# A change to a kernel

A Trainium2 kernel in raw Bass. Each change is traced through the code before it is run; then its result is given, and at the end why.

## The inputs

From the reference program:

~~~python
D_MODEL = 1024
BATCH = 1
SEQ = 256
DEPTH = 2
N_HEADS = 16
HEAD_DIM = D_MODEL // N_HEADS
D_FF = 4 * D_MODEL
N_A_LAYERS = DEPTH // 2
N_B_LAYERS = DEPTH - N_A_LAYERS
MOBA_BLOCK = 256
MOBA_TOPK = 3
MOBA_Q_CHUNK = 16
FOX_Q_BLOCK = 128
RMS_EPS = 1e-6
NEG_INF = -1e30
DEPTH_2 = 1
EXPAND = 2
D_MIX = EXPAND * D_MODEL
D_SSD = D_MIX // 2
D_MLA = D_MIX - D_SSD
SSD_HEAD_DIM = 64
SSD_HEADS = D_SSD // SSD_HEAD_DIM
SSD_GROUPS = 2
SSD_HPG = SSD_HEADS // SSD_GROUPS
SSD_STATE = 128
CONV_WIDTH = 4
CHUNK = 128
MLA_HEADS = 8
QK_NOPE = 64
QK_ROPE = 32
QK_DIM = QK_NOPE + QK_ROPE
V_HEAD = D_MLA // MLA_HEADS
Q_LORA = 384
KV_LORA = 256
ROPE_THETA = 10000.0
Q_BLOCK = 128
D_FF_2 = 2816
N_MOD = 9
EPS = 1e-6
D_CONV = D_SSD + 2 * SSD_GROUPS * SSD_STATE
IN_WIDTHS = (D_SSD, D_SSD, SSD_GROUPS * SSD_STATE, SSD_GROUPS * SSD_STATE,
             SSD_HEADS, Q_LORA, KV_LORA, QK_ROPE)
D_IN_PROJ = sum(IN_WIDTHS)
IN_SPLITS = tuple(int(v) for v in np.cumsum(IN_WIDTHS)[:-1])
def setup_inputs(seed=0):
    out = dict(first_inputs(seed))
    for name, value in second_inputs(seed + 1).items():
        if name != "x":
            out[name + "_2"] = value
    return out
def setup_inputs(seed=0):
    import zlib
    import numpy as np
    out = dict(_drawn_inputs(seed))
    spreads = {}
    factors = {'attn_norm': 8.0,
     'kv_norm': 8.0,
     'mlp_norm': 3.275,
     'final_norm': 2.708,
     'conv_b_2': 7.442,
     'd_skip_2': 7.442,
     'ssd_norm_w_2': 3.302,
     'q_norm_w_2': 8.0,
     'kv_norm_w_2': 3.142,
     'mla_norm_w_2': 3.257,
     'norm_ffn2_2': 3.438}
    for name, (base, spread) in spreads.items():
        noise = np.random.default_rng([zlib.crc32(name.encode()), seed]).standard_normal(out[name].shape)
        drawn = base * np.exp(spread * noise) if base else spread * noise
        out[name] = __import__('jax').numpy.asarray(drawn.astype(out[name].dtype))
    for name, factor in factors.items():
        out[name] = (out[name] * factor).astype(out[name].dtype)
    return out
~~~

## The kernel

This version passes the check below. Parts that the changes do not touch are left out, as marked.

~~~python
import itertools
from contextlib import ExitStack
import numpy as np
import concourse.bass as bass
from concourse import mybir
ALU = mybir.AluOpType
ACT = mybir.ActivationFunctionType
AX_X = mybir.AxisListType.X
F32 = mybir.dt.float32
F32R = mybir.dt.float32r
I32 = mybir.dt.int32
U32 = mybir.dt.uint32
P = 128
S = 256
TT = S // P
D = 1024
CT = D // P
# ... lines 18 to 21 left out
HM = 8
# ... lines 23 to 25 left out
VH = 128
# ... lines 27 to 32 left out
TAILW = 16 + QL + KVL + ROPE
DT0, CQ0, CKV0, KR0 = 0, 16, 16 + QL, 16 + QL + KVL
UNIT = 2048
AW = UNIT // CT
RING = 3
# ... lines 38 to 44 left out
N_MLP = 2 * F1 // AW
# ... lines 46 to 48 left out
U_FFN1 = U_MLP1 + N_MLP
N_FFN = 3 * F2 // AW
U_TAIL = U_FFN1 + N_FFN
# ... lines 52 to 54 left out
U_Z = U_TAIL + 14
U_OUT = U_Z + 4
U_FFN2 = U_OUT + 8
U_END = U_FFN2 + N_FFN
CH1 = F1 // AW
CH2 = F2 // AW
CHUNK0 = {"mlp0": 0, "mlp1": CH1, "ffn1": 2 * CH1, "ffn2": 2 * CH1 + CH2}
MLP_BODY = 3
FFN_BODY = 2
X_BANK = [4, 5, 6, 4, 5, 4]
STAGES = ["attn0", "o0", "mlp0", "kv", "q", "o1", "mlp1", "ffn1", "mix", "lat", "mla", "ssd", "ffn2"]
PAIRS = {s: 3 if s == "lat" else 4 for s in STAGES}
PAIR0 = {s: sum(PAIRS[r] for r in STAGES[:i]) for i, s in enumerate(STAGES)}
TR_STAGES = [s for s in STAGES if s not in ("q", "o0", "o1")]
TR0 = {s: sum(PAIRS[r] for r in TR_STAGES[:i]) for i, s in enumerate(TR_STAGES)}
# ... lines 70 to 75 stand in the diff
PART = {"ffn1": 0, "mix": 1, "ffn2": 2, "out": 3}
ROWS_A = [("attn_norm", 16), ("mlp_norm", 16), ("kv_norm", 8), ("norm_ffn1_2", 8), ("norm_mix_2", 8),
          ("norm_ffn2_2", 8), ("ssd_norm_w_2", 8), ("mla_norm_w_2", 8), ("q_norm_w_2", 3), ("kv_norm_w_2", 2),
# ... lines 79 to 88 left out
def build(nc, t_in, out):
    g = t_in
    with ExitStack() as ctx:
        def sb(name, shape, dt=F32):
            return ctx.enter_context(nc.sbuf_tensor(name, shape, dt))
        def sem(name):
            return ctx.enter_context(nc.semaphore(name))
        raw = sb("raw", [P, RING, UNIT])
        whi = sb("whi", [P, RING, UNIT], F32R)
        wlo = sb("wlo", [P, RING, UNIT], F32R)
        x = sb("x", [P, TT, D])
        xn = sb("xn", [P, TT, D])
        ah = sb("ah", [P, CT, S], F32R)
        al = sb("al", [P, CT, S], F32R)
# ... lines 103 to 138 left out
        ps = ctx.enter_context(nc.psum_tensor("ps", [P, 8, 512], F32))
# ... lines 140 to 168 left out
        tmp2 = wflat[:, 1024:2048].rearrange("p (b n) -> p b n", b=2)
# ... lines 170 to 179 left out
        w_landed = [sem(f"w_landed{r}") for r in range(RING)]
        w_hi = sem("w_hi")
        w_lo = sem("w_lo")
        w_used = sem("w_used")
# ... lines 184 to 201 left out
        x_part = sem("x_part")
# ... lines 203 to 209 left out
        xn_act = sem("xn_act")
        xn_dve = sem("xn_dve")
# ... lines 212 to 218 stand in the diff
        qk_copied = sem("qk_copied")
        tok_copied = sem("tok_copied")
# ... lines 221 to 236 left out
        h_sq = sem("h_sq")
# ... lines 238 to 319 left out
        def slot(n):
            return n % RING
        def w_view(buf, s, kn, n):
            return buf[:, s, 0:kn * n].rearrange("p (c n) -> p c n", c=kn)
        def bank(b, n=512):
# ... lines 325 to 353 left out
        def load_rows(eng, tbl, names, row0):
            for name, k in names:
                v = g[name]
                src = {1: lambda: v.rearrange("(r n) -> r n", n=P),
# ... lines 358 to 360 left out
                eng.dma_start(rows[row0[name]:row0[name] + k, tbl, :], src).then_inc(landed_, 16)
        block = ctx.enter_context(nc.Block())
        @block.sync
        def _(sp):
            for t in range(TT):
                sp.dma_start(x[:, t], g["x"][0, t * P:(t + 1) * P, :]).then_inc(x_landed[t], 16)
            def load(n, s, src, land=None):
                kn, w = src.shape[1], src.shape[2]
                if not isinstance(n, int) or n >= RING:
                    sp.wait_ge(w_lo, n - RING + 1)
                sp.dma_start(w_view(raw, s, kn, w), src).then_inc(w_landed[s], 16)
# ... lines 372 to 411 left out
            def attention(n0, wq, wk, k0, wv, v0):
                for m, u in enumerate(QK_POS):
# ... lines 414 to 416 left out
                    if n0 + u == 0:
                        sp.dma_start(w_view(raw, 0, CT, AW)[:, 0:4], w[:, 0:4, col:col + AW]).then_inc(first_landed, 16)
                        sp.dma_start(w_view(raw, 0, CT, AW)[:, 4:8], w[:, 4:8, col:col + AW]).then_inc(w_landed[0], 16)
# ... lines 420 to 462 left out
            def link(ins):
                n[0] += 1
                ins.then_inc(pstep, 1)
                pool.wait_ge(pstep, n[0])
# ... lines 467 to 507 left out
        def _(act):
            A = nc.scalar
            done = [0]
            def split(n, s, size=UNIT):
                act.wait_ge(w_landed[s], landed(n, s))
                if not isinstance(n, int) or n >= RING:
                    act.wait_ge(w_used, used(n))
                A.activation(whi[:, s, 0:size], raw[:, s, 0:size], ACT.Copy).then_inc(w_hi, 1)
            def landed(n, s):
                if isinstance(n, int):
                    return 16 * (n // RING + 1)
                b, i = n
                return i * 32 + 16 * (b // RING + 1)
            def used(n):
                if isinstance(n, int):
                    return n - RING + 1
                b, i = n
                return i * 6 + (b - RING + 1)
            def splits(upto):
# ... lines 527 to 532 stand in the diff
                        act.wait_ge(x_landed[t], 16)
                    else:
                        act.wait_ge(x_ready, 2 * (j - 1) + t + 1)
                    A.activation(xn[:, t], x[:, t], ACT.Square, accum_out=sums[:, t:t + 1]).then_inc(sq_done, 1)
            def gained(stage_name, dst, gain, shift=None, npairs=4, bank_of=TBANK, ntiles=CT, first=0):
                for j in range(first, npairs):
                    act.wait_ge(tr_done, TR0[stage_name] + j + 1)
                    if stage_name == "q":
                        act.wait_ge(in_ready, PAIR0["kv"] + j + 1)
                    n = min(2, ntiles - 2 * j)
                    for q in range(n):
                        c = 2 * j + q
                        n0 = P if stage_name == "mix" and j == 0 else 0
                        src = ps[:, bank_of[j], q * S + n0:(q + 1) * S]
                        if shift is None:
                            ins = A.activation(dst[:, c], src, ACT.Copy, scale=gain(c))
                        else:
                            if j >= 2 and q == 0:
# ... lines 551 to 556 stand in the diff
                A.activation(xn[:, 1], x[:, 1], ACT.Copy, scale=newt[:, 2, 1:2]).then_inc(xn1_done, 1)
            def gate_copy(k, factor):
                act.wait_ge(gate_ps, k + 1)
                A.activation(gB[:], banks(0, D), ACT.Copy, scale=factor).then_inc(gate_done, 1)
            def part_squares(b, t):
                for v in range(2):
                    cols = slice(512 * v, 512 * v + 512)
                    act.wait_ge(x_part, 4 * b + 2 * t + v + 1)
                    ins = A.activation(fscr[:, 2 * t + v] if b == 0 else xn[:, t, cols], x[:, t, cols], ACT.Square, scale=D ** -0.5,
                                       accum_out=sums[:, 2 * t + v:2 * t + v + 1])
                    if b == 0:
                        act.wait_ge(xg_part, 2 * t + v + 1)
                        ins = A.activation(fscr[:, 4 + 2 * t + v], xn[:, t, cols], ACT.Square, scale=D ** -0.5,
# ... lines 570 to 582 left out
            def part_square(b, t, v):
                cols = slice(512 * v, 512 * v + 512)
                act.wait_ge(x_part, 4 * b + 2 * t + v + 1)
                return A.activation(xn[:, t, cols], x[:, t, cols], ACT.Square, scale=D ** -0.5,
                                    accum_out=sums[:, 2 * t + v:2 * t + v + 1])
            def part_norm(b, ahead=None):
                root_table()
                for t in range(TT):
# ... lines 591 to 600 left out
                    A.activation(xn[:, t, cols], (xn if b == 0 else x)[:, t, cols], ACT.Copy,
                                 scale=newt[:, 2, t:t + 1]).then_inc(xn_act, 1)
            def plain(h0, j, dst):
                act.wait_ge(pv_done, h0 + 4 * (j + 1))
                A.activation(dst.rearrange("p c n -> p (c n)"), bank(4 + j % 2), ACT.Copy).then_inc(in_hi, 1)
# ... lines 606 to 614 left out
            def p_copy(hg, h):
# ... lines 616 to 618 left out
                A.activation(pt[:, h % 2], bank(2 + h % 2, SEG), ACT.Copy).then_inc(p_copied, 1)
            def w_copy(hg, h):
# ... lines 621 to 623 left out
                A.activation(pt4[:, h % 4], bank(2 + h % 2, SEG), ACT.Copy).then_inc(p_copied, 1)
# ... lines 625 to 630 left out
            def conv_tap0(u):
                act.wait_ge(w_used, U_X[u] + 1)
# ... lines 633 to 643 left out
            def kv_copy(half):
                act.wait_ge(w_used, U_KV[half] + 1)
                src = banks(0, 768).rearrange("p (h n) -> p h n", h=4)
                A.activation(ktok[:, 0].rearrange("p (h n) -> p h n", h=HM)[:, 4 * half:4 * half + 4, 0:NOPE],
                             src[:, :, 0:NOPE], ACT.Copy)
                A.activation(vm[:, 0].rearrange("p (h n) -> p h n", h=HM)[:, 4 * half:4 * half + 4],
                             src[:, :, NOPE:192], ACT.Copy).then_inc(mq_tok, 1)
# ... lines 651 to 667 left out
            def tok_copy(idx, b0, dst):
                act.wait_ge(w_used, TOK_END[idx])
                act.wait_ge(r_ready, idx + 1)
                A.activation(dst, banks(b0, dst.shape[1]), ACT.Copy, scale=newt[:, 2, 0:1]).then_inc(tok_copied, 1)
            def chunk(cs, used_units, b, silu, buf):
                cs1 = cs + 1
                act.wait_ge(w_used, used_units)
                if not isinstance(cs, int) or cs > 0:
                    act.wait_ge(h_sq, cs)
                    act.wait_ge(h_hi, cs)
                if silu:
                    A.activation(hr, bank(b), ACT.Silu).then_inc(gated, 1)
                    act.wait_ge(h_sq, cs1)
                    A.activation(hh[:, buf].rearrange("p c n -> p (c n)"), hs, ACT.Copy).then_inc(h_hi, 1)
# ... lines 682 to 697 left out
            def swiglu(n0, c0):
                def body(i):
                    for j in range(FFN_BODY):
# ... lines 701 to 703 left out
                        used = n0 + 3 * (FFN_BODY * i + j) + 1 if isinstance(i, int) and i else up_end(n0, i, j, 3, FFN_BODY)
# ... lines 705 to 729 left out
            A.activation(whi[:, 0, 0:1024], raw[:, 0, 0:1024], ACT.Copy).then_inc(first_hi, 1)
            gained("attn0", ah, col(vA, COL_A, "attn_norm"), first=2)
            act.wait_ge(w_landed[0], 16)
            A.activation(whi[:, 0, 1024:UNIT], raw[:, 0, 1024:UNIT], ACT.Copy).then_inc(w_hi, 1)
# ... lines 734 to 749 left out
            A.activation(wfh[:], wf[:], ACT.Copy).then_inc(wf_hi, 1)
# ... lines 751 to 758 left out
            gained("q", bh, col(vA, COL_A, "attn_norm", CT))
# ... lines 760 to 766 left out
            gained("mlp1", ah, col(vA, COL_A, "mlp_norm", CT), bank_of=O_BANK)
            square(3)
            mlp(U_MLP1, CHUNK0["mlp1"])
            splits(U_FFN1)
            part_norm(PART["ffn1"])
# ... lines 772 to 778 stand in the diff
            part_norm(PART["mix"], mod(1))
            gained("mix", ah, *mod(1))
            splits(U_TAIL + 5)
            act.wait_ge(w_used, TOK_END[2])
            A.activation(tail[:, 0], banks(0, TAILW), ACT.Copy).then_inc(tail_act, 1)
            act.wait_ge(tail_act, 1)
            act.wait_ge(tail_dve, 1)
            for t in range(TT):
                A.activation(xn[:, t, 0:QL], tail[:, t, CQ0:CQ0 + QL], ACT.Square, accum_out=sums[:, t:t + 1])
                ins = A.activation(xn[:, t, QL:QL + KVL], tail[:, t, CKV0:CKV0 + KVL], ACT.Square,
# ... lines 789 to 807 left out
            act.wait_ge(w_used, U_UQ + 2)
            A.activation(qtok[:, 0], banks(0, 768), ACT.Copy).then_inc(mq_tok, 1)
# ... lines 810 to 825 left out
            A.activation(xs[:, 0], banks(0, D), ACT.Copy).then_inc(xs_tok, 1)
            conv_silu(5)
            splits(U_Z + 3)
            act.wait_ge(w_used, U_Z + 2)
# ... lines 830 to 845 left out
            A.activation(rowc[0:H], rowf[0:H], ACT.Copy).then_inc(crow_hi, 1)
            act.wait_ge(r_ready, 3)
            A.activation(xn[:, 1], xn[:, 1], ACT.Copy, scale=newt[:, 2, 1:2]).then_inc(mla_act, 1)
            act.wait_ge(ac_done, 1)
            for h in range(H):
# ... lines 851 to 856 left out
                if 1 <= h <= 4:
                    gained("mla", bh, col(vA, COL_A, "mla_norm_w_2"), first=h - 1, npairs=h, bank_of=MLA_BANK)
# ... lines 859 to 861 left out
            for t in range(TT):
                act.wait_ge(y_ready, t + 1)
                for gr in range(2):
                    ins = A.activation(xn[:, t, 512 * gr:512 * gr + 512], xs[:, t, 512 * gr:512 * gr + 512],
                                       ACT.Square, accum_out=sums[:, 2 * t + gr:2 * t + gr + 1])
                ins.then_inc(ssd_sq, 1)
            splits(U_OUT + 4)
            gained("ssd", ah, col(vA, COL_A, "ssd_norm_w_2"))
# ... lines 870 to 876 stand in the diff
            for t in range(TT):
                part_squares(PART["out"], t)
                root(PART["out"], t)
            act.wait_ge(r_part, 2 * PART["out"] + 2)
            act.wait_ge(pre_out, 1)
            A.activation(x[:, 1, 0:512], hr, ACT.Copy, scale=newt[:, 2, 1:2]).then_inc(out_act, 1)
# ... lines 883 to 885 left out
        def _(dve):
            V = nc.vector
            n = [0]
            done = [0]
            def link(ins):
                n[0] += 1
                ins.then_inc(dstep, 1)
                dve.wait_ge(dstep, n[0])
            def split(u, s, size=UNIT):
                if isinstance(u, int):
                    dve.wait_ge(w_hi, u + 1)
                else:
                    dve.wait_ge(w_hi, u[1] * 6 + (u[0] + 1))
                V.tensor_tensor(wlo[:, s, 0:size], raw[:, s, 0:size], whi[:, s, 0:size].bitcast(F32),
                                ALU.subtract).then_inc(w_lo, 1)
            def splits(upto):
# ... lines 902 to 907 stand in the diff
                link(V.tensor_scalar(m, sums[:, 0:cols], 1.0 / width, EPS, ALU.mult, ALU.add))
                link(V.tensor_scalar(guess.bitcast(U32), m.bitcast(U32), 1, None, ALU.logical_shift_right))
                link(V.tensor_scalar(y.bitcast(I32), guess.bitcast(I32), -1.0, float(0x5F3759DF), ALU.mult, ALU.add))
                for step in range(3):
# ... lines 912 to 914 left out
                    if step < 2 or ready is None:
                        link(ins)
                if ready is not None:
# ... lines 918 to 930 left out
            def norm(j):
                dve.wait_ge(sq_done, 2 * j + 2)
                r = rstd(2, D, r_ready)
                V.tensor_scalar(xn[:, 0], x[:, 0], r[:, 0:1], None, ALU.mult).then_inc(xn_done, 1)
            def flat(a):
# ... lines 936 to 941 stand in the diff
                    elif shift is None:
                        for q in range(min(2, ntiles - 2 * j)):
                            c = 2 * j + q
                            src = ps[:, bank_of[j], q * S:(q + 1) * S]
                            ins = V.scalar_tensor_tensor(lo[:, c], src, gain(c), hi[:, c].bitcast(F32),
                                                         ALU.mult, ALU.subtract)
                    else:
                        link(V.tensor_copy(flat(hi[:, 2 * j:2 * j + 2]), tmp2[:, j % 2]))
# ... lines 950 to 955 stand in the diff
                link(V.tensor_copy(ah[:, 0:2, tt], v))
                return V.tensor_tensor(al[:, 0:2, tt], v, ah[:, 0:2, tt].bitcast(F32), ALU.subtract)
            def plain(stage_name, j, hi, lo):
                dve.wait_ge(in_hi, PAIR0[stage_name] + j + 1)
                V.tensor_tensor(flat(lo), bank(4 + j % 2), flat(hi).bitcast(F32), ALU.subtract).then_inc(in_ready, 1)
            def qk_copy(n0, m):
                dve.wait_ge(w_used, n0 + QK_POS[m] + 1)
# ... lines 963 to 967 left out
            def tok_copy(idx, b0, dst):
                dve.wait_ge(w_used, TOK_END[idx])
# ... lines 970 to 977 left out
            def o_part(h0, lo, hi):
                dve.wait_ge(exped, h0 + hi)
                link(V.reciprocal(rinv[:, :, lo:hi], rs[:, :, lo:hi]))
                dve.wait_ge(pv_done, h0 + hi)
                half, n = lo // (HM // 2), (hi - lo) * VH
                src = lambda t: ps[:, 7, t * VH:t * VH + VH] if hi == HM else ps[:, 6 - 2 * half + t, 0:n]
# ... lines 984 to 1044 left out
            def residual_wait(idx, t):
                if t == 0:
                    dve.wait_ge(half_done, HALF0[idx] + 1)
                else:
                    dve.wait_ge(w_used, RES_END[idx])
            def part_wait(idx, t, v):
                if t == TT - 1 and v == 1:
                    dve.wait_ge(w_used, RES_END[idx])
                else:
                    dve.wait_ge(half_done, HALF0[idx] + 2 * t + v + 1)
            def residual(idx):
                for t in range(TT):
                    for v, done_ in ((0, x_half), (1, x_ready)):
                        if t == 0:
                            dve.wait_ge(half_done, HALF0[idx] + v + 1)
                        else:
                            dve.wait_ge(w_used, RES_END[idx] - 1 + v)
# ... lines 1062 to 1085 left out
            def part_rstd(b, t):
                m, y, r, half = newt[:, 0, t:t + 1], newt[:, 3, t:t + 1], newt[:, 2, t:t + 1], newt[:, 4, t:t + 1]
# ... lines 1088 to 1105 left out
            def part_scale(b):
                V.tensor_scalar(xn[:, 1, 0:512], (xn if b == 0 else x)[:, 1, 0:512], newt[:, 2, 1:2], None,
                                ALU.mult).then_inc(xn_dve, 1)
            def gained_parts(idx, k):
                dve.wait_ge(nb_landed, 16)
                for t in range(TT):
                    for v in range(2):
                        cols = slice(v * 512, v * 512 + 512)
                        part_wait(idx, t, v)
                        V.scalar_tensor_tensor(x[:, t, cols], bank(2 * t + v), rsq[:, k, t:t + 1], x[:, t, cols],
                                               ALU.mult, ALU.add).then_inc(x_part, 1)
                        dve.wait_ge(x_part, 2 * t + v + 1)
                        V.tensor_tensor(xn[:, t, cols], x[:, t, cols], nB[:, cols], ALU.mult).then_inc(xg_part, 1)
# ... lines 1119 to 1154 left out
            def gated_part(idx, b, t):
                for v in range(2):
# ... lines 1157 to 1159 left out
                    V.tensor_tensor(x[:, t, cols], x[:, t, cols], xn[:, t, cols], ALU.add).then_inc(x_part, 1)
# ... lines 1161 to 1168 left out
            def chunk(cs, b, silu, buf):
# ... lines 1170 to 1172 left out
                if silu:
                    V.tensor_tensor(hs, hr, bank(b + 1), ALU.mult).then_inc(h_sq, 1)
                else:
                    V.tensor_tensor(hs, hr, hr, ALU.mult).then_inc(h_sq, 1)
                dve.wait_ge(h_sq, cs + 1)
                dve.wait_ge(h_hi, cs + 1)
                V.tensor_tensor(flat(hl[:, buf]), hs, flat(hh[:, buf]).bitcast(F32), ALU.subtract).then_inc(h_ready, 1)
# ... lines 1180 to 1254 left out
            def rows_lo(k):
                dve.wait_ge(crow_hi, k)
                V.tensor_tensor(rowc[32:32 + H], rowf[0:H], rowc[0:H].bitcast(F32), ALU.subtract).then_inc(crow_done, 1)
# ... lines 1258 to 1267 left out
            V.tensor_tensor(wlo[:, 0, 0:1024], raw[:, 0, 0:1024], whi[:, 0, 0:1024].bitcast(F32),
                            ALU.subtract).then_inc(first_lo, 1)
            gained("attn0", ah, al, gcol("attn_norm"), first=2)
            dve.wait_ge(w_hi, 1)
            V.tensor_tensor(wlo[:, 0, 1024:UNIT], raw[:, 0, 1024:UNIT], whi[:, 0, 1024:UNIT].bitcast(F32),
                            ALU.subtract).then_inc(w_lo, 1)
# ... lines 1274 to 1289 left out
            V.tensor_tensor(wfl[:], wf[:], wfh[:].bitcast(F32), ALU.subtract).then_inc(wf_done, 1)
# ... lines 1291 to 1314 left out
            V.scalar_tensor_tensor(sm[:, 5], sm[:, 0], 0.0, sm[:, 4], ALU.min, ALU.subtract).then_inc(lf_done, 1)
# ... lines 1316 to 1324 left out
            gained("mlp1", ah, al, gcol("mlp_norm", CT), bank_of=O_BANK)
# ... lines 1326 to 1329 left out
                modulation(k, normw)
            gate_diag(0)
            splits(U_FFN1)
            gained_parts(3, 1)
# ... lines 1334 to 1340 stand in the diff
            gated_parts(4, PART["mix"])
            splits(U_TAIL + 1)
            gained("mix", ah, al, *mod(1))
            splits(U_TAIL + 5)
            dve.wait_ge(w_used, TOK_END[2])
# ... lines 1346 to 1368 left out
            dve.wait_ge(w_used, U_UQ + 2)
# ... lines 1370 to 1388 left out
            def kv_copy(half):
                dve.wait_ge(w_used, U_KV[half] + 1)
                src = banks(2, 768).rearrange("p (h n) -> p h n", h=4)
                V.tensor_copy(kt4[:, 1, 4 * half:4 * half + 4, 0:NOPE], src[:, :, 0:NOPE])
                V.tensor_copy(vm[:, 1].rearrange("p (h n) -> p h n", h=HM)[:, 4 * half:4 * half + 4],
                              src[:, :, NOPE:192]).then_inc(mq_tok2, 1)
# ... lines 1395 to 1456 left out
            V.tensor_scalar(xn[:, 0], xn[:, 0], r[:, 0:1], None, ALU.mult).then_inc(mla_done, 1)
# ... lines 1458 to 1462 left out
            dve.wait_ge(w_used, U_Z + 4)
# ... lines 1464 to 1488 left out
            for t in range(TT):
                for gr in range(2):
                    half = xs[:, t, 512 * gr:512 * gr + 512]
                    ins = V.tensor_scalar(half, half, r[:, 2 * t + gr:2 * t + gr + 1], None, ALU.mult)
                ins.then_inc(y_ready, 1)
            splits(U_OUT + 4)
            gained("ssd", ah, al, gcol("ssd_norm_w_2"))
            gate_diag(2)
# ... lines 1497 to 1503 stand in the diff
            for t in range(TT):
                gated_part(6, PART["out"], t)
                if t == 1:
                    dve.wait_ge(x_part, 4 * PART["out"] + 3)
                    V.tensor_tensor(hr, x[:, 1, 0:512], nB[:, 0:512], ALU.mult).then_inc(pre_out, 1)
                part_rstd(PART["out"], t)
# ... lines 1510 to 1514 left out
        def _(pe):
            T = nc.tensor
            def unit_wait(n):
                if isinstance(n, int):
                    pe.wait_ge(w_lo, n + 1)
                else:
                    pe.wait_ge(w_lo, n[1] * 6 + (n[0] + 1))
            def a_unit(n, s, b, xh, xl, stage_name=None):
                if stage_name == "attn0":
                    pe.wait_ge(first_lo, 1)
                else:
                    unit_wait(n)
                wh, wl = w_view(whi, s, CT, AW), w_view(wlo, s, CT, AW)
                for m in range(AW // P):
                    o = ps[:, b, m * S:(m + 1) * S]
                    for c in range(CT):
                        if stage_name == "attn0" and m == 0 and c == 4:
                            unit_wait(n)
                        if stage_name and m == 0 and c % 2 == 0:
                            pe.wait_ge(in_ready, PAIR0[stage_name] + c // 2 + 1)
                        wmh, wml = wh[:, c, m * P:(m + 1) * P], wl[:, c, m * P:(m + 1) * P]
# ... lines 1536 to 1541 stand in the diff
                wh, wl = w_view(whi, s, CT, AW), w_view(wlo, s, CT, AW)
                o = ps[:, b, m * S:(m + 1) * S]
                for c in range(CT):
                    wmh, wml = wh[:, c, m * P:(m + 1) * P], wl[:, c, m * P:(m + 1) * P]
                    T.matmul(o, wmh, xh[:, c], start=(c == 0), stop=False)
                    T.matmul(o, wmh, xl[:, c], start=False, stop=False)
                    ins = T.matmul(o, wml, xh[:, c], start=False, stop=(c == CT - 1))
                if m == AW // P - 1:
                    ins.then_inc(w_used, 1)
            def last_d_unit(n, s, xh, xl, c0):
                unit_wait(n)
                wh, wl = w_view(whi, s, 2, D), w_view(wlo, s, 2, D)
                for t in range(TT):
# ... lines 1555 to 1560 left out
                    ins.then_inc(half_done if t == 0 else w_used, 1)
            def last_pair(first, last, ready):
                units = (first, last)
                def part(u, t, v, k, row):
                    n, s, xh, xl, c0 = units[u]
# ... lines 1566 to 1569 left out
                for u in range(2):
                    pe.wait_ge(*ready[u])
                    unit_wait(units[u][0])
# ... lines 1573 to 1580 left out
                for v in range(2):
                    for u in range(2):
                        for k, row in rows_:
                            ins = part(u, 1, v, k, row)
                        if v == 1:
                            ins.then_inc(w_used, 1)
                        elif u == 1:
                            ins.then_inc(half_done, 1)
            def d_unit(n, s, b0, kn, width, xh, xl, c0, first, last, stage_name=None, per_t=2):
                unit_wait(n)
                wh, wl = w_view(whi, s, kn, width), w_view(wlo, s, kn, width)
                for k in range(kn):
                    c = c0 + k
                    if stage_name and c % 2 == 0:
                        pe.wait_ge(in_ready, PAIR0[stage_name] + c // 2 + 1)
# ... lines 1596 to 1605 left out
                ins.then_inc(w_used, 1)
# ... lines 1607 to 1610 left out
            def transposes(src, ready, bank_of=TBANK, ntiles=CT, before=None):
                for t in range(TT):
                    if isinstance(ready[t], tuple):
                        pe.wait_ge(*ready[t])
                    for c in range(ntiles):
                        if isinstance(ready[t], dict) and c in ready[t]:
                            pe.wait_ge(*ready[t][c])
                        if t == 0 and before and c in before:
                            pe.wait_ge(*before[c])
                        o = ps[:, bank_of[c // 2], (c % 2) * S + t * P:(c % 2) * S + (t + 1) * P]
                        ins = T.transpose(o, src[:, t, c * P:(c + 1) * P], ident[:])
                        if t == TT - 1 and (c % 2 == 1 or c == ntiles - 1):
                            ins.then_inc(tr_done, 1)
            def raw_T(j, before=None, bank_of=TBANK):
                transposes(x, [{0: (x_half, TT * (j - 1) + t + 1), 4: (x_ready, 2 * (j - 1) + t + 1)}
                               for t in range(TT)], bank_of, before=before)
            def r_rows(k):
                pe.wait_ge(rdiag_done, k + 1)
                T.matmul(ps[:, 3, S:2 * S], cum[:, P:S], rdiag.rearrange("p t n -> p (t n)"), start=True,
                         stop=True).then_inc(rrow_ps, 1)
            def part_T(b):
                pe.wait_ge(xn_act, 2 * b + 1)
                for _ in range(3):
                    for c in range(CT):
                        T.transpose(ps[:, TBANK[c // 2], (c % 2) * S:(c % 2) * S + P], xn[:, 0, c * P:(c + 1) * P],
                                    ident[:])
                transposes(xn, [(xn_act, 2 * b + 1), {0: (xn_dve, b + 1), 4: (xn_act, 2 * b + 2)}])
            def mla_heads(h0):
                def weights_T(h):
                    pe.wait_ge(exped, h0 + h + 1)
                    if h >= 2:
                        pe.wait_ge(p_copied, h0 + h - 1)
                    for k in range(3):
                        ins = T.transpose(ps[:, 2 + h % 2, k * P:(k + 1) * P], pb[:, h % 2, k * P:(k + 1) * P], ident[:])
                    ins.then_inc(p_tr, 1)
                def values(h):
                    pe.wait_ge(p_copied, h0 + h + 1)
                    half, hc = divmod(h, HM // 2)
                    if h == 0:
                        pe.wait_ge(z_done, 1)
                    elif hc == 0:
# ... lines 1652 to 1669 left out
            def wo_part(n, t, v, c, first, last):
                wh, wl = w_view(whi, slot(n), 4, 512), w_view(wlo, slot(n), 4, 512)
                tt = slice(t * P, (t + 1) * P)
                xh, xl = (hh[:, c // 2, c % 2, tt], hl[:, c // 2, c % 2, tt]) if c < 6 else (ah[:, c, tt], al[:, c, tt])
# ... lines 1674 to 1677 left out
            def block_heads(n0, h0, att, stage_name, qh, ql):
# ... lines 1679 to 1693 left out
                def values(h):
                    pe.wait_ge(p_copied, h0 + h + 2)
                    if h >= 8 and h % 4 == 0:
                        pe.wait_ge(in_ready, PAIR0[stage_name] + h // 4 - 1)
                    c = (h % 4) // 2
                    pair = []
# ... lines 1700 to 1706 left out
                def fill(h):
# ... lines 1708 to 1714 left out
                    xh, xl = (qh, ql) if m % 2 else (ah, al)
# ... lines 1716 to 1719 left out
                for h in range(H):
# ... lines 1721 to 1724 left out
                    else:
                        if h + 2 < H:
                            score(h + 2)
                        for c, t in FIRST_WO[h - WOVEN]:
                            if c == 0 and t == 0:
                                unit_wait(n0 + 12)
                            if c % 2 == 0 and t == 0:
                                pe.wait_ge(in_ready, PAIR0[stage_name] + c // 2 + 1)
                            ins = wo_part(n0 + 12, t, 0, c, c == 0, False)
                        if h == H - 1:
                            ins.then_inc(w_used, 1)
# ... lines 1736 to 1766 left out
            def wo_units(n0, stage_name):
                unit_wait(n0 + 1)
# ... lines 1769 to 1771 left out
                ins.then_inc(w_used, 1)
                for t in range(TT):
                    for v in range(2):
                        if t == 0:
                            unit_wait(n0 + 2 + v)
                        for c in range(4, 8):
                            if t == 0 and v == 0 and c % 2 == 0:
                                pe.wait_ge(in_ready, PAIR0[stage_name] + c // 2 + 1)
                            ins = wo_part(n0 + 2 + v, t, v, c, False, c == 7)
                        ins.then_inc(half_done if t == 0 else w_used, 1)
            def mlp(n0, c0, stage_name, b0, nb):
                def up_(n, s, cs, b, name=None):
                    if not isinstance(cs, int) or cs - c0 >= MLP_BODY:
                        pe.wait_ge(gated, cs - (MLP_BODY - 1))
                    a_unit(n, s, b, ah, al, name)
                def body(i, ada=True):
                    st_ = isinstance(i, int)
                    for j in range(MLP_BODY):
                        u = n0 + 1 + 2 * j + (2 * MLP_BODY * i if st_ else 0)
                        up_(u if st_ else (u, i), slot(u), i * MLP_BODY + (c0 + j + 1), 4 + (j + 1) % MLP_BODY)
                        if j == 0 and ada and not (st_ and i == 0):
                            ada_sum(i + (b0 - 1))
                        if n0 == U_MLP1 and st_ and i * MLP_BODY + j == CH1 - 2:
                            last_pair((u + 1, slot(u + 1), hh[:, j], hl[:, j], 0),
                                      (u + 2, slot(u + 2), hh[:, 0], hl[:, 0], 0),
                                      [(h_ready, c0 + CH1 - 1), (h_ready, c0 + CH1)])
                            return
# ... lines 1799 to 1805 stand in the diff
                for i in range(nb, (CH1 - 1) // MLP_BODY):
                    body(i, i == nb)
                if nb == (CH1 - 1) // MLP_BODY:
# ... lines 1809 to 1811 left out
                pe.wait_ge(h_ready, c0 + CH1)
                last_d_unit(n0 + N_MLP - 1, slot(n0 + N_MLP - 1), hh[:, 0], hl[:, 0], 0)
            def swiglu(n0, c0, stage_name, gates):
                def pair(u, i, cs, b, name=None):
                    if not isinstance(cs, int) or cs - c0 >= FFN_BODY:
                        pe.wait_ge(h_sq, cs - (FFN_BODY - 1))
                    a_unit(u if i is None else (u, i), slot(u), b, ah, al, name)
                    a_unit(u + 1 if i is None else (u + 1, i), slot(u + 1), b + 1, ah, al)
                last = (CH2 - 1) // FFN_BODY - 1
                def body(i):
                    st_ = isinstance(i, int)
                    for j in range(FFN_BODY):
                        u = n0 + 2 + 3 * j + (3 * FFN_BODY * i if st_ else 0)
                        pair(u, None if st_ else i, i * FFN_BODY + (c0 + j + 1), 4 + 2 * ((j + 1) % FFN_BODY))
                        if st_ and i == last and j == FFN_BODY - 1:
                            last_pair((u + 2, slot(u + 2), hh[:, j], hl[:, j], 0),
                                      (u + 3, slot(u + 3), hh[:, 0], hl[:, 0], 0),
                                      [(h_ready, c0 + CH2 - 1), (h_ready, c0 + CH2)])
                            return
# ... lines 1831 to 1837 stand in the diff
                    body(i)
                body(last)
            pe.wait_ge(ident_done, 1)
# ... lines 1841 to 1866 left out
            for c in range(CT):
                if c % 2 == 0:
                    pe.wait_ge(in_ready, PAIR0["kv"] + c // 2 + 1)
# ... lines 1870 to 1881 left out
            a_unit(U_ATT1 + 2, slot(U_ATT1 + 2), QK_BANK[2], ah, al)
            for u in range(3):
# ... lines 1884 to 1888 left out
                d_unit(U_ATT1 + U_V + u, slot(U_ATT1 + U_V + u), 4, 2, D, ah, al, 2 * u, u == 0, False)
            pe.wait_ge(krow_landed, 16)
            block_heads(U_ATT1, H, 1, "o1", bh, bl)
            wo_units(U_WO1, "o1")
            raw_T(3, bank_of=O_BANK)
            mlp(U_MLP1, CHUNK0["mlp1"], "mlp1", ADA0, ADA1)
            pe.wait_ge(x_part, 4 * PART["ffn1"] + 2)
            gate_rows(0, (0, 1))
            part_T(PART["ffn1"])
            swiglu(U_FFN1, CHUNK0["ffn1"], "ffn1", 1)
            def tail_half(t):
                tt = slice(t * P, (t + 1) * P)
                wh, wl = w_view(whi, slot(U_TAIL), 2, TAILW), w_view(wlo, slot(U_TAIL), 2, TAILW)
                outs = [(ps[:, 2 * t + v // 512, 0:min(512, TAILW - v)], v, min(v + 512, TAILW))
                        for v in range(0, TAILW, 512)]
                for k in range(2):
                    for x_, w_ in ((ah, wh), (ah, wl), (al, wh)):
                        for o, v, e in outs:
                            ins = T.matmul(o, x_[:, k, tt], w_[:, k, v:e], start=(k == 0 and x_ is ah and w_ is wh),
# ... lines 1908 to 1919 left out
            pe.wait_ge(xn_act, 2 * mix + 1)
# ... lines 1921 to 1923 left out
            unit_wait(U_TAIL)
# ... lines 1925 to 1927 left out
            pe.wait_ge(in_ready, PAIR0["mix"] + 1)
            tail_half(1).then_inc(w_used, 1)
# ... lines 1930 to 1940 left out
            def z_part(u, t, o, first, last):
                n, c0 = U_Z + u, 4 * (u % 2)
                wh, wl = w_view(whi, slot(n), 4, 512), w_view(wlo, slot(n), 4, 512)
# ... lines 1944 to 1961 left out
            pe.wait_ge(in_ready, PAIR0["lat"] + 3)
# ... lines 1963 to 1991 left out
            unit_wait(U_Z + 2)
            z_part(2, 0, bank(4), True, False)
            z_part(2, 1, bank(5), True, True).then_inc(w_used, 1)
# ... lines 1995 to 1997 left out
            unit_wait(U_Z + 3)
# ... lines 1999 to 2014 left out
            z_part(3, 1, bank(4), True, True).then_inc(w_used, 1)
# ... lines 2016 to 2032 left out
            for h in range(H):
# ... lines 2034 to 2036 left out
                half, hc = divmod(h, 8)
                if h == 0:
                    pe.wait_ge(gate_done, 2)
                elif hc == 0:
                    pe.wait_ge(in_ready, PAIR0["mla"] + 2)
                cols = slice(hc * DH, (hc + 1) * DH)
                m_, v = pb[:, h % 2], [xdt[:, t, h * DH:(h + 1) * DH] for t in range(TT)]
                T.matmul(ps[:, Y_BANK[half][0], cols], m_[:, 0:P], v[0], start=True, stop=True)
                T.matmul(ps[:, Y_BANK[half][1], cols], m_[:, P:S], v[0], start=True, stop=False)
                T.matmul(ps[:, Y_BANK[half][1], cols], m_[:, S:SEG], v[1], start=False, stop=True).then_inc(y_done, 1)
            pe.wait_ge(in_ready, PAIR0["mla"] + 4)
            for u in range(3):
                d_unit(U_OUT + u, slot(U_OUT + u), 0, 2, D, bh, bl, 2 * u, u == 0, False)
            transposes(xs, [(y_ready, TT + t + 1) for t in range(TT)])
            d_unit(U_OUT + 3, slot(U_OUT + 3), 0, 2, D, bh, bl, 6, False, False)
            for u in range(4, 6):
                d_unit(U_OUT + u, slot(U_OUT + u), 0, 2, D, ah, al, 2 * u - 8, False, False, "ssd")
            last_pair((U_OUT + 6, slot(U_OUT + 6), ah, al, 4), (U_OUT + 7, slot(U_OUT + 7), ah, al, 6),
                      [(in_ready, PAIR0["ssd"] + 3), (in_ready, PAIR0["ssd"] + 4)])
            pe.wait_ge(x_part, 4 * PART["ffn2"] + 2)
            gate_rows(2, (0, 1))
            part_T(PART["ffn2"])
            swiglu(U_FFN2, CHUNK0["ffn2"], "ffn2", 3)
_INS = ["x", "attn_norm", "moba_w_qkv", "fox_w_q", "w_o", "kv_norm", "w_kv", "w_f", "b_f", "mlp_norm", "w_up",
        "w_down", "final_norm", "c_2", "positions_2", "w_ada_2", "b_ada_2", "norm_ffn1_2", "ffn1_w_gate_2",
        "ffn1_w_up_2", "ffn1_w_down_2", "norm_mix_2", "w_in_2", "conv_w_2", "conv_b_2", "dt_bias_2", "a_log_2",
# ... lines 2063 to 2081 left out
~~~

## The check

Each version is built for the chip and then run in the instruction-level simulator with its race detector on. The run must end, and the outputs must be finite and agree with the reference within bounds. A version can fail by a data race, a semaphore race, a deadlock, NaN or inf, wrong values, a read of memory that it has not written, or a refusal by the build. The simulator fills memory that was never written with NaN and refuses most reads of bytes that still belong to an earlier tile.

## Change 1, to the kernel above

~~~diff
--- before.py
+++ after.py
@@ -70,6 +70,7 @@
 TR0["q"] = TR0["kv"]
 NORMS = ["attn0", "mlp0", "kv", "mlp1", "final", "ffn1", "mix", "ffn2", "out"]
 TBANK = [4, 6, 5, 7]
+TILE = {"ffn1": 0, "ffn2": 1}
 MLA_BANK = [4, 7, 2, 3]
 O_PARTS = [(0, 4), (4, 7), (7, 8)]
 Y_BANK = [[5, 6], [4, 7]]
@@ -212,7 +213,11 @@
         xn_done = sem("xn_done")
         tr_done = sem("tr_done")
         in_hi = sem("in_hi")
+        tile_hi = sem("tile_hi")
+        tile_ready = sem("tile_ready")
         in_ready = sem("in_ready")
+        up_hi = sem("up_hi")
+        up_lo = sem("up_lo")
         dstep = sem("dstep")
         astep = sem("astep")
         pstep = sem("pstep")
@@ -527,6 +532,13 @@
                 while done[0] <= upto:
                     split(done[0], slot(done[0]), unit_size(done[0]))
                     done[0] += 1
+            def up_split(n):
+                s, half = slot(n), UNIT // 2
+                act.wait_ge(w_landed[s], landed(n, s))
+                act.wait_ge(w_used, used(n))
+                A.activation(whi[:, s, 0:half], raw[:, s, 0:half], ACT.Copy).then_inc(up_hi, 1)
+                A.activation(whi[:, s, half:UNIT], raw[:, s, half:UNIT], ACT.Copy).then_inc(w_hi, 1)
+                done[0] += 1
             def square(j):
                 for t in range(TT):
                     if j == 0:
@@ -551,6 +563,8 @@
                                 act.wait_ge(in_ready, PAIR0[stage_name] + j - 1)
                             ins = A.activation(tmp2[:, j % 2, q * S + n0:(q + 1) * S], src, ACT.Identity, scale=gain(c),
                                                bias=shift(c))
+                            if c == 0 and stage_name in TILE:
+                                ins.then_inc(tile_hi, 1)
                     ins.then_inc(in_hi, 1)
             def scale_rows(idx):
                 act.wait_ge(r_ready, idx + 1)
@@ -772,7 +786,7 @@
             act.wait_ge(mod_done, 3)
             mod = lambda k: (lambda c: mgain[:, k, c:c + 1], lambda c: modT[:, k, c:c + 1])
             gained("ffn1", ah, *mod(0))
-            splits(U_FFN1 + 1)
+            up_split(U_FFN1 + 1)
             gate_copy(0, 0.5)
             swiglu(U_FFN1, CHUNK0["ffn1"])
             splits(U_TAIL)
@@ -870,7 +884,7 @@
             splits(U_FFN2)
             part_norm(PART["ffn2"])
             gained("ffn2", ah, *mod(2))
-            splits(U_FFN2 + 1)
+            up_split(U_FFN2 + 1)
             gate_copy(2, 0.5)
             swiglu(U_FFN2, CHUNK0["ffn2"])
             root_table()
@@ -902,6 +916,15 @@
                 while done[0] <= upto:
                     split(done[0], slot(done[0]), unit_size(done[0]))
                     done[0] += 1
+            def up_split(u, k):
+                s, half = slot(u), UNIT // 2
+                dve.wait_ge(up_hi, k)
+                V.tensor_tensor(wlo[:, s, 0:half], raw[:, s, 0:half], whi[:, s, 0:half].bitcast(F32),
+                                ALU.subtract).then_inc(up_lo, 1)
+                dve.wait_ge(w_hi, u + 1)
+                V.tensor_tensor(wlo[:, s, half:UNIT], raw[:, s, half:UNIT], whi[:, s, half:UNIT].bitcast(F32),
+                                ALU.subtract).then_inc(w_lo, 1)
+                done[0] += 1
             norms = [0]
             def rstd(cols, width, ready=None):
                 m, guess, y, p = (newt[:, k, 0:cols] for k in range(4))
@@ -936,6 +959,12 @@
                 return a.rearrange("p c n -> p (c n)")
             def gained(stage_name, hi, lo, gain, shift=None, npairs=4, bank_of=TBANK, ntiles=CT, first=0):
                 for j in range(first, npairs):
+                    if stage_name in TILE and j == 0:
+                        dve.wait_ge(tile_hi, TILE[stage_name] + 1)
+                        first_tile(hi, lo, 0).then_inc(tile_ready, 1)
+                        dve.wait_ge(in_hi, PAIR0[stage_name] + 1)
+                        first_tile(hi, lo, 1).then_inc(in_ready, 1)
+                        continue
                     dve.wait_ge(in_hi, PAIR0[stage_name] + j + 1)
                     if stage_name == "mix" and j == 0:
                         ins = half_split(1)
@@ -950,6 +979,10 @@
                         ins = V.tensor_tensor(flat(lo[:, 2 * j:2 * j + 2]), tmp2[:, j % 2],
                                               flat(hi[:, 2 * j:2 * j + 2]).bitcast(F32), ALU.subtract)
                     ins.then_inc(in_ready, 1)
+            def first_tile(hi, lo, c):
+                src = tmp2[:, 0, c * S:(c + 1) * S]
+                link(V.tensor_copy(hi[:, c], src))
+                return V.tensor_tensor(lo[:, c], src, hi[:, c].bitcast(F32), ALU.subtract)
             def half_split(t):
                 tt = slice(t * P, t * P + P)
                 v = tmp2[:, 0].rearrange("p (c n) -> p c n", c=2)[:, :, tt]
@@ -1334,7 +1367,7 @@
             def mod(k):
                 return lambda c: mgain[:, k, c:c + 1], lambda c: modT[:, k, c:c + 1]
             gained("ffn1", ah, al, *mod(0))
-            splits(U_FFN1 + 1)
+            up_split(U_FFN1 + 1, 1)
             swiglu(U_FFN1, CHUNK0["ffn1"])
             splits(U_TAIL)
             dve.wait_ge(gate_done, 1)
@@ -1497,7 +1530,7 @@
             splits(U_FFN2)
             gated_parts(5, PART["ffn2"])
             gained("ffn2", ah, al, *mod(2))
-            splits(U_FFN2 + 1)
+            up_split(U_FFN2 + 1, 2)
             swiglu(U_FFN2, CHUNK0["ffn2"])
             dve.wait_ge(gate_done, 3)
             dve.wait_ge(nb_landed, 32)
@@ -1536,6 +1569,37 @@
                         T.matmul(o, wmh, xh[:, c], start=(c == 0), stop=False)
                         T.matmul(o, wmh, xl[:, c], start=False, stop=False)
                         ins = T.matmul(o, wml, xh[:, c], start=False, stop=(c == CT - 1))
+                ins.then_inc(w_used, 1)
+            def entry_unit(n, s, b, xh, xl, stage_name, tile=None, within=None):
+                unit_wait(n)
+                wh, wl = w_view(whi, s, CT, AW), w_view(wlo, s, CT, AW)
+                for c in range(CT):
+                    if c == 0 and tile is not None:
+                        pe.wait_ge(tile_ready, tile + 1)
+                    elif c % 2 == 0 or (c == 1 and tile is not None):
+                        pe.wait_ge(in_ready, PAIR0[stage_name] + c // 2 + 1)
+                    for m in range(AW // P):
+                        if within and (c, m) == (1, 1):
+                            within()
+                        o = ps[:, b, m * S:(m + 1) * S]
+                        wmh, wml = wh[:, c, m * P:(m + 1) * P], wl[:, c, m * P:(m + 1) * P]
+                        T.matmul(o, wmh, xh[:, c], start=(c == 0 and m == 0), stop=False)
+                        T.matmul(o, wmh, xl[:, c], start=False, stop=False)
+                        ins = T.matmul(o, wml, xh[:, c], start=False, stop=(c == CT - 1 and m == AW // P - 1))
+                ins.then_inc(w_used, 1)
+            def up_unit(n, s, b, k):
+                wh, wl = w_view(whi, s, CT, AW), w_view(wlo, s, CT, AW)
+                for c in range(CT):
+                    if c == 0:
+                        pe.wait_ge(up_lo, k)
+                    elif c == 4:
+                        unit_wait(n)
+                    for m in range(AW // P):
+                        o = ps[:, b, m * S:(m + 1) * S]
+                        wmh, wml = wh[:, c, m * P:(m + 1) * P], wl[:, c, m * P:(m + 1) * P]
+                        T.matmul(o, wmh, ah[:, c], start=(c == 0 and m == 0), stop=False)
+                        T.matmul(o, wmh, al[:, c], start=False, stop=False)
+                        ins = T.matmul(o, wml, ah[:, c], start=False, stop=(c == CT - 1 and m == AW // P - 1))
                 ins.then_inc(w_used, 1)
             def half_unit(n, s, b, xh, xl, m, stage_name=None):
                 unit_wait(n)
@@ -1799,7 +1863,7 @@
                         pe.wait_ge(h_ready, i * MLP_BODY + (c0 + j + 1))
                         d_unit(u + 1 if st_ else (u + 1, i), slot(u + 1), 0, 2, D, hh[:, j], hl[:, j], 0,
                                st_ and i == 0 and j == 0, False)
-                up_(n0, slot(n0), c0, 4, stage_name)
+                entry_unit(n0, slot(n0), 4, ah, al, stage_name)
                 body(0)
                 with pe.Fori(1, nb) as i:
                     body(i)
@@ -1831,7 +1895,9 @@
                         pe.wait_ge(h_ready, i * FFN_BODY + (c0 + j + 1))
                         d_unit(u + 2 if st_ else (u + 2, i), slot(u + 2), 0, 2, D, hh[:, j], hl[:, j], 0,
                                st_ and i == 0 and j == 0, False)
-                pair(n0, None, c0, 4, stage_name)
+                pe.wait_ge(h_sq, c0 - (FFN_BODY - 1))
+                entry_unit(n0, slot(n0), 4, ah, al, stage_name, TILE[stage_name])
+                up_unit(n0 + 1, slot(n0 + 1), 5, {"ffn1": 1, "ffn2": 2}[stage_name])
                 pe.wait_ge(gate_done, gates)
                 body(0)
                 with pe.Fori(1, last) as i:
~~~

### Trace

1. The hunks, in order.
- `TILE` table: `ffn1` 0, `ffn2` 1.
- New semaphores `tile_hi`, `tile_ready`, `up_hi`, `up_lo`.
- ACT `up_split(n)`: splits `raw` into `whi` in two 1024-column halves, with `up_hi` then `w_hi`.
- ACT `gained`: `tile_hi` on the c=0 activation of the two FFN stages.
- ACT calls: `up_split(U_FFN1 + 1)` and `up_split(U_FFN2 + 1)` replace `splits`.
- DVE `up_split(u, k)`: two halves of `wlo`, with `up_lo` then `w_lo`.
- DVE `gained`: pair 0 of the FFN stages in two tiles, with `tile_ready` then `in_ready`; new `first_tile` on `tmp2`, `ah`, `al`.
- DVE calls: `up_split` with k=1 and k=2.
- PE `entry_unit`, c outer and m inner, and `up_unit`, waiting on halves.
- `mlp` entry: `entry_unit` on bank 4. `swiglu` entry: an `h_sq` wait, `entry_unit` on bank 4 with a tile number, `up_unit` on bank 5.

2. Semaphore counts. `tile_hi` rises once per FFN stage, to 1 and then 2. DVE waits `TILE[stage_name] + 1`, so 1 and 2. `tile_ready` follows the same pattern, against PE's `tile + 1`. `in_ready` still gets one increment per pair: `first_tile(hi, lo, 1).then_inc(in_ready, 1)` followed by `continue` replaces the one at the end of the loop. In ACT, n=2 for j=0, so c=0 (q=0) carries `tile_hi` and c=1 carries `in_hi`; neither instruction gets two increments. The counts agree.

3. `up_split`. The split of unit U_FFN1+1 makes one `up_hi` and one `w_hi`; DVE makes one `up_lo` and one `w_lo`. Per-unit totals of `w_hi` and `w_lo` are unchanged, and `done[0] += 1` keeps both cursors. `act.wait_ge(w_used, used(n))` asks for n-2 used units, as `split` did for n >= RING. A half is 1024 columns, which is 4 c-blocks of AW=256. PE reads c 0..3 after `pe.wait_ge(up_lo, k)` and c 4..7 after `unit_wait(n)` at c==4. The extents match. `wlo` half 0 on DVE follows `up_hi`, so `whi` half 0 is written by then.

4. Can the new waits form a cycle? DVE does `gained("ffn1")` before `up_split`, and ACT does the same. PE's `entry_unit` needs `tile_ready` and `in_ready`, both from `gained`. ACT's `up_split` needs `w_used` of U_FFN1-1, which the MLP's last units supply before the FFN. `pe.wait_ge(h_sq, c0 - (FFN_BODY - 1))` asks for c0-1 chunk squares, and the preceding MLP chunks total c0. For ffn1, 2*CH1-1 of 2*CH1 are needed. No cycle shows.

5. Accumulation flags. `start=(c == 0 and m == 0)` is issued once for the bank. The Trainium skill's PSUM page says that `first_mm` clears the written-bits of the whole 2 KiB bank over the quadrants written, and that a later matmul without it overwrites where the bit is clear. So m=1 (columns 256..511) at c=0 overwrites with `wmh*xh`, sets its bits, and the next two products add. The two groups use disjoint columns and only the first matmul in the bank carries start. Both halves come out right in banks 4 and 5.

6. `tmp2` and `ah`/`al`. `first_tile(hi, lo, 0)` reads `tmp2[:, 0, 0:256]` after `tile_hi`; tile 1 reads columns 256..511 after `in_hi`. Each high part is linked before the subtraction reads it. ACT rewrites `tmp2[:, 0]` at j=2 only after `in_ready` for j-1 pairs beyond the base, which is raised after tile 1. PE reads c=0 after `tile_ready` and c=1 after `in_ready` at base+1 (`c == 1 and tile is not None`, c // 2 = 0). Operand reads are ordered.

7. Now bank 4 as a destination. `TBANK = [4, 6, 5, 7]`, and `transposes` places c at `ps[:, bank_of[c // 2], (c % 2) * S + ...]`. So bank 4 holds c=0 in columns 0..255 and c=1 in columns 256..511. ACT's `gained("ffn1", ah, *mod(0))` uses the default `TBANK`, and its read is `src = ps[:, bank_of[j], q * S + n0:(q + 1) * S]`. For c=1 that is bank 4, columns 256..511.

8. Is that c=1 read finished before PE writes bank 4? The call is `entry_unit(n0, slot(n0), 4, ah, al, stage_name, TILE[stage_name])`. Trip c=0 waits `unit_wait(n0)` and `tile_ready >= 1`. It then issues m=0 on `ps[:, 4, 0:256]` and m=1 on `ps[:, 4, 256:512]`. Working backwards: `tile_ready` comes from DVE's `first_tile(0)`, which waited `tile_hi`, which ACT raised on completing the c=0 activation. The c=1 activation comes after that on ACT, and only `in_hi` reports it. DVE waits `in_hi` only after issuing the `tile_ready` instructions. The chain never passes through the c=1 read.

9. Could another PE wait cover it? `unit_wait(U_FFN1)` needs `w_lo`, whose split DVE does in `splits(U_FFN1)` before `gained`. `h_sq` is older. `part_T` waits `xn_act` and `xn_dve`, both before the transposes. `pe.wait_ge(gate_done, gates)` stands after both units. PE first waits `in_ready` at base+1 for c=1, after all six c=0 matmuls. Nothing orders them.

10. The overlap itself. The m=1, c=0 matmul writes exactly the bytes the c=1 activation reads: PSUM bank 4, columns 256..511, all partitions. The m=0 matmuls write the same bank at other columns, which the skill's PSUM page counts as a collision too when concurrent. The removed `pair(n0, None, c0, 4, stage_name)` went through `a_unit`, where `pe.wait_ge(in_ready, PAIR0[stage_name] + c // 2 + 1)` at m=0, c=0 came before any write to bank 4; that in turn required `in_hi` for the whole pair. In time, two DVE instructions separate `tile_hi` from `tile_ready`, so ACT may often finish first. That is timing, not an order.

11. Remaining places. `up_unit` on bank 5 is TBANK[2]; ACT's reads of pair 2 precede `in_ready` base+3, waited at c=4 of `entry_unit`. That closes. The `mlp` entries pass no tile, so c=0 waits `in_ready` base+1 before writing bank 4, the same first wait that `a_unit` had before its first bank write. `ffn2` repeats step 8 with `tile_ready >= 2`.

12. Weighing. Counts, halves, flags and operand reads hold. One fault stands: PE's first-chunk writes to bank 4 are unordered with ACT's read of tile c=1 in the same bank, on every schedule, first at ffn1. Values may well come out right if ACT is quick, but a race detector should report the missing order. The forecast is a data race on PSUM bank 4.

Verdict before the run: it fails with a data race (chance of passing: 6 in 100).

### Result

The version failed with a data race.

~~~text
PsumBankConflict: PSUM bank conflict (core 0): PE WRITE(ps) and the earlier Activation READ(ps) both use PSUM bank 4, partitions 0-31, and nothing orders them: the earlier instruction is Activation instruction #347 and engine PE is only synchronized with Activation instructions through #346.
Prior Instruction I-1422 : ACT Activation out=[dt.float32@work_set+1280:[[2304, 128], [1, 256]]] in=[dt.float32@ps_set+2304:[[4096, 128], [1, 256]], dt.float32@modT_set+1:[[72, 128], [1, 1]], dt.float32@mgain_set+1:[[24, 128], [1, 1]], 0] func=ActivationFunctionType.Identity  update:S[in_hi]++1
Current Instruction I-7451 :  PE Matmult wait:S[tile_ready]>=1 out=[dt.float32@ps_set+2048:[[4096, 128], [1, 256]]] in=[dt.float32r@ah_set:[[2048, 128], [1, 256]], dt.float32r@whi_set:[[6144, 128], [1, 128]]] start_tensor_calc=True stop_tensor_calc=False tile_size=(128, 128) tile_position=(0, 0) 
~~~

## Trying a fix

Steps 7 to 10 found it. Activation #347, the `in_hi` read at ps_set+2304, is tile c=1; PE's write at ps_set+2048 knows only #346, tile c=0. PE must also wait for `in_hi`; this keeps the early start ahead of DVE's second tile.

~~~diff
--- before.py
+++ after.py
@@ -1577,4 +1577,5 @@
                     if c == 0 and tile is not None:
                         pe.wait_ge(tile_ready, tile + 1)
+                        pe.wait_ge(in_hi, PAIR0[stage_name] + 1)
                     elif c % 2 == 0 or (c == 1 and tile is not None):
                         pe.wait_ge(in_ready, PAIR0[stage_name] + c // 2 + 1)
~~~

`in_hi` at base+1 is raised by the c=1 activation itself, so both ACT reads of bank 4 precede PE's first write, at ffn1 and at ffn2. DVE already waits for the same count, and later increments follow on ACT in order, so no semaphore race is expected. The activation depends only on finished transposes, so no cycle arises. What remains is a fault hidden behind the first, such as the bank-wide accumulation flags or the half splits; both traced clean. Chance of passing: 88 in 100.

The patched version passed the check.

The pass confirms that the added `in_hi` wait orders both sites and brings no deadlock; it was not run on a chip. It cures the fault. Only the overlap of PE's c=0 products with ACT's c=1 read is given up. "PE must also wait" is too strong: DVE could await `in_hi` before `first_tile(hi, lo, 0)`. "depends only on finished transposes" omits `act.wait_ge(mod_done, 3)`, which closes no cycle.

## Why change 1 failed

The rule is in the Trainium skill's PSUM page: two engines may not touch one bank and quadrant unordered, even at disjoint columns. Before the change, `a_unit` waited for `in_ready` of the whole pair before its first write to bank 4, and that increment came after `in_hi`.

On a chip (not run), the skill gives `PSUM_COLLISION` and wrong reads if the accesses overlap; the two DVE instructions between make that a matter of timing.

The trace in hindsight. Step 8 decided it: the `tile_ready` chain never passes through the c=1 read. Step 10 put the m=1 overwrite of the same columns first, but also named m=0 at other columns, which is the reported pair.

Step 9 is false in "both before the transposes": in `part_T` the `xn_dve` wait and the second `xn_act` wait stand inside them, at t=1, c=0 and c=4. The finding does not depend on this.

Step 11 holds for the `mlp` entries: `mlp1` uses `O_BANK`, whose value is left out, but the argument rests only on the first wait being the one that `a_unit` had in the kernel that passed. The patched version keeps those entries, and `up_unit` too. Steps 2 to 6 recount correctly; the patched version keeps those lines as well.

To carry over. When a wait on a whole pair is replaced by a wait on its first tile, check the PSUM bank that the released matmul writes against every read or write that another engine may still make in the same quadrants of that bank, at any columns, as well as the operands it reads.
